# A change to a kernel

A Trainium2 kernel in Tile. Each change is traced through the code before it is run; then its result is given, and at the end why.

## The inputs

From the reference program:

~~~python
D_MODEL = 1024
BATCH = 1
SEQ = 2048
DEPTH = 1
HEAD_DIM = 64
RWKV_HEADS = 8
RWKV_DIM = RWKV_HEADS * HEAD_DIM
LORA_W = 64
LORA_A = 64
LORA_G = 128
RWKV_COLS = 3 * RWKV_DIM + LORA_W + LORA_A + LORA_G
ATTN_PATTERNS = ((128, 1), (512, 4), (2048, 16))
ATTN_HEADS_PER_GROUP = 4
ATTN_HEADS = ATTN_HEADS_PER_GROUP * len(ATTN_PATTERNS)
ATTN_DIM = ATTN_HEADS * HEAD_DIM
ATTN_COLS = 3 * ATTN_DIM
ATTN_OUT_DIM = ATTN_HEADS_PER_GROUP * HEAD_DIM
ROT_DIM = HEAD_DIM // 4
ROPE_THETA = 500000.0
N_BRANCH = 2
IN_COLS = RWKV_COLS + ATTN_COLS + N_BRANCH * D_MODEL
MOE_GROUPS = 4
EXPERTS_PER_GROUP = 8
N_EXPERTS = MOE_GROUPS * EXPERTS_PER_GROUP
TOP_K_INNER = 2
D_EXPERT = D_MODEL // 2
MOE_BLOCK = 128
NORM_EPS = 1e-6
GN_EPS = 64e-5
kernel_name = 'hybrid_rwkv7_dilated_attn_hier_moe'
~~~

The reference program's inputs, by name, type and shape:

~~~text
x: float32 [1, 2048, 1024]
positions: int32 [1, 2048]
norm1_g: float32 [1, 1024]
w_in: float32 [1, 1024, 6144]
mu_prev: float32 [1, 1792]
mu_next: float32 [1, 1792]
w_decay0: float32 [1, 2, 512]
w_decay_up: float32 [1, 2, 64, 512]
a_gate0: float32 [1, 2, 512]
a_gate_up: float32 [1, 2, 64, 512]
g_up: float32 [1, 128, 512]
k_k: float32 [1, 512]
k_a: float32 [1, 512]
r_k: float32 [1, 8, 64]
gn_w: float32 [1, 512]
gn_b: float32 [1, 512]
w_rwkv_out: float32 [1, 512, 1024]
q_norm_g: float32 [1, 64]
k_norm_g: float32 [1, 64]
w_attn_out: float32 [1, 256, 1024]
b_merge: float32 [1, 2, 1024]
w_out: float32 [1, 1024, 1024]
norm2_g: float32 [1, 1024]
w_router_group: float32 [1, 1024, 4]
b_router_group: float32 [1, 4]
w_router_expert: float32 [1, 1024, 32]
b_router_expert: float32 [1, 32]
w_gate: float32 [1, 32, 1024, 512]
w_up: float32 [1, 32, 1024, 512]
w_down: float32 [1, 32, 512, 1024]
~~~

## The kernel

This version passes the check below. Parts that the changes do not touch are left out, as marked.

~~~python
import math
from contextlib import ExitStack
from itertools import chain
import concourse.bass as bass
import concourse.tile as tile
from concourse import mybir
from concourse._compat import with_exitstack
F32 = mybir.dt.float32
F32R = mybir.dt.float32r
I32 = mybir.dt.int32
U32 = mybir.dt.uint32
AF = mybir.ActivationFunctionType
OP = mybir.AluOpType
AX = mybir.AxisListType
PSUM = bass.MemoryType.PSUM
DRAM = bass.MemoryType.DRAM
T = 2048
D = 1024
KT = D // 128
NT = T // 128
H = 8
N = 64
HD = H * N
CH = 32
RC = 1792
AC = 2304
AH = 4
NE = 32
DE = 512
EPS = 1e-6
GN_EPS = 64e-5
CS = 11
FILL_PREP, FILL_FIRST, FILL_STEP, FILL_INV, FILL_LAST = 4, 6.5, (3.1, 3.1, 3.1), 6.5, 2.5
@with_exitstack
def hybrid_layer_kernel(ctx, tc, x, positions, norm1_g, w_in, mu_prev, mu_next, w_decay0, w_decay_up, a_gate0,
# ... lines 36 to 39 left out
    V, S, G, PE = nc.vector, nc.scalar, nc.gpsimd, nc.tensor
    ctx.enter_context(nc.allow_low_precision("float32r parts of an exact float32 split"))
    counter = [0]
    def mk(pool, shape, dt, tag=None, **kw):
        counter[0] += 1
        return pool.tile(shape, dt, tag=tag or f"u{counter[0]}", name=f"{tag or 'u'}_{counter[0]}", **kw)
    def pool(name, bufs=1, space=None, stack=None, **kw):
        if space is not None:
            kw["space"] = space
        return (stack or ctx).enter_context(tc.tile_pool(name=name, bufs=bufs, **kw))
    dram = pool("dram", space=DRAM)
    def scratch(name, shape, dt=F32):
        return mk(dram, shape, dt, tag=name)
# ... lines 53 to 64 left out
    inv_d = scratch("inv_d", [H, T])
    bon_d = scratch("bon_d", [2, H, T])
    cst = pool("cst")
    ident = mk(cst, [128, 128], F32, "ident")
# ... lines 69 to 72 left out
    P = mk(sxp, [128, 72], F32, "prmT")
    DP = mk(sxp, [128, 64], F32, "drv")
# ... lines 75 to 78 left out
    def rsqrt(pl, y, v, shape, tag):
        t = mk(pl, shape, F32, tag)
        V.tensor_scalar(y.bitcast(I32), v.bitcast(I32), 1, None, op0=OP.logical_shift_right)
        V.tensor_scalar(y.bitcast(I32), y.bitcast(I32), -1, 0x5F3759DF, op0=OP.mult, op1=OP.add)
        for _ in range(3):
            V.tensor_tensor(t, y, y, op=OP.mult)
            V.scalar_tensor_tensor(t, t, -0.5, v, op0=OP.mult, op1=OP.mult)
            V.scalar_tensor_tensor(y, t, 1.5, y, op0=OP.add, op1=OP.mult)
    hp2 = pool("hp2", 1, None, stS, side="right")
    wp2 = pool("wp2", 1, None, stS, side="right")
    NRAW, NWH = 2, 5
# ... lines 90 to 92 left out
    def by_residue(ap):
        return ap.rearrange("p (j m) -> p j m", j=4)
    def natural(ap):
        return ap.rearrange("p (m j) -> p j m", j=4)
    def quarter(pl, tag, **kw):
        return [mk(pl, [128, 2, 2, 512], F32R, tag + (str(a) if not kw else ""), **kw) for a in range(4)]
    def columns(c, a):
        raw = mk(wp2, [128, KT // 2, 128], F32, "raw2", bufs=NRAW)
        (nc.sync if c % 2 else nc.scalar).dma_start(raw, winT[:, 4 * a:4 * a + 4, c * 128:(c + 1) * 128])
        wh = mk(wp2, [128, 2, KT // 2, 128], F32R, "wh2", bufs=NWH)
        S.activation(wh[:, 0], raw, AF.Copy)
        V.tensor_tensor(wh[:, 1], raw, wh[:, 0], op=OP.subtract)
        return wh
    def parameters(pl):
        prow = mk(pl, [72, 128], F32, "prow", bufs=1)
        r0 = 0
        for ap, n in ((mu_prev[0].rearrange("(c p) -> c p", p=128), 14),
                      (mu_next[0].rearrange("(c p) -> c p", p=128), 14),
                      (w_decay0[0].rearrange("d (c p) -> (d c) p", p=128), 8),
                      (a_gate0[0].rearrange("d (c p) -> (d c) p", p=128), 8),
                      (k_k[0].rearrange("(c p) -> c p", p=128), 4),
                      (k_a[0].rearrange("(c p) -> c p", p=128), 4),
# ... lines 115 to 128 left out
    with ExitStack() as st:
# ... lines 130 to 137 left out
        with ExitStack() as s1:
# ... lines 139 to 144 left out
            for f in range(2):
                pg = mk(ps1, [128, 512], F32, "tp")
                PE.matmul(pg, grow[:, D:], grow[:, f * 512:(f + 1) * 512], start=True, stop=True)
                V.tensor_copy(g1[:, f * 512:(f + 1) * 512], pg)
            for i2 in range(NT // 2):
                q, j0 = i2 // 2, i2 % 2 * 2
                if i2 == 6:
                    s0.close()
                    hq.append(quarter(pool("hT3", 1, None, st), "hq3"))
                if i2 == 1:
                    parameters(xp)
                if i2 in (2, 3):
                    first.append(columns(4, i2 - 2))
                xt = mk(xa if i2 < 6 else xp, [128, 2, D], F32, "xt")
                ss = mk(xp, [128, 2], F32, "ss")
# ... lines 160 to 169 left out
                for k2 in range(KT // 2):
# ... lines 171 to 175 left out
                    hv = hq[q][k2][:, :, :, j0 * 128:j0 * 128 + 256]
                    S.activation(hv[:, :, 0], pt, AF.Copy)
                    V.tensor_tensor(hv[:, :, 1], pt, hv[:, :, 0], op=OP.subtract)
        with ExitStack() as s1:
# ... lines 180 to 214 left out
        def normalise(pr):
            for i4 in range(4):
                ts_ = slice(i4 * 512, (i4 + 1) * 512)
                kr = mk(up, [128, 512], F32, "vs", bufs=2)
                nc.sync.dma_start(kr, rkk_d[4 + pr, :, ts_])
                ib = mk(up, [128, 512], F32, "vs", bufs=2)
                for e in range(2):
                    nc.scalar.dma_start(ib[e * 64:(e + 1) * 64],
                                        inv_d[2 * pr + e:2 * pr + e + 1, ts_].to_broadcast([64, 512]))
                V.scalar_tensor_tensor(kr, ib, P[:, 44 + pr:45 + pr], kr, op0=OP.mult, op1=OP.mult)
                nc.sync.dma_start(rkk_d[8 + pr, :, ts_], kr)
        for n_, c in enumerate([4, 5, 6, 7, 12, 13, 0, 1, 2, 3, 8, 9, 10, 11]):
            whs = [columns(c, a) for a in range(2)] if n_ else first
            u = mk(upu, [128, T + 2], F32, "u", bufs=2)
            V.memset(u[:, 0:1], 0.0)
            V.memset(u[:, T + 1:T + 2], 0.0)
            for q in range(4):
                pp = mk(ps2, [128, 512], F32, "pp", bufs=3)
                n = 0
                for k in range(KT):
                    for a, b in ((0, 0), (0, 1), (1, 0)):
                        PE.matmul(pp, whs[k // 4][:, a, k % 4], hq[q][k // 2][:, k % 2, b], start=n == 0,
                                  stop=n == 3 * KT - 1)
                        n += 1
                S.activation(natural(u[:, 1 + q * 512:1 + (q + 1) * 512]), by_residue(pp), AF.Copy)
            dst = sx if c == 12 else mk(up, [128, T], F32, "m")
            S.activation(dst, u[:, 1:T + 1], AF.Copy, scale=DP[:, c:c + 1])
            V.scalar_tensor_tensor(dst, u[:, 0:T], P[:, c:c + 1], dst, op0=OP.mult, op1=OP.add)
            V.scalar_tensor_tensor(dst, u[:, 2:T + 2], P[:, 14 + c:15 + c], dst, op0=OP.mult, op1=OP.add)
            if c < 8:
                nc.sync.dma_start(rkk_d[c], dst)
            if 4 <= c < 8:
                pr = c - 4
                S.activation(u[:, 0:T], dst, AF.Square, scale=P[:, 44 + pr:45 + pr])
                for i in range(NT):
                    o = ssq[:, :128].rearrange("p (h i) -> p h i", h=H)[:, 2 * pr:2 * pr + 2, i]
                    PE.matmul(o, u[:, i * 128:(i + 1) * 128], blk, start=True, stop=True)
            elif 8 <= c < 12:
                for i4 in range(4):
# ... lines 254 to 257 left out
                    vs = mk(up, [128, 512], F32, "vs", bufs=2)
                    S.activation(vs, pt, AF.Copy)
                    nc.sync.dma_start(v_d.rearrange("(i p) f -> p i f", p=128)[:, i4 * 4:i4 * 4 + 4,
                                                                              (c - 8) * 128:(c - 7) * 128],
# ... lines 262 to 264 left out
            elif c == 13:
                S.activation(dst, dst, AF.Tanh, scale=0.5)
                V.tensor_scalar(dst, dst, 0.5, 0.5, op0=OP.mult, op1=OP.add)
                nc.sync.dma_start(sg_d, dst)
# ... lines 269 to 282 left out
                normalise(n_ - 5)
    NC = T // CH
    stB = ctx.enter_context(ExitStack())
    sc = pool("scan", 1, None, stB)
    wk = pool("wk", 1, None, stB)
    WC = mk(sc, [128, NC, H], F32, "WC")
    qrow = mk(wk, [40, 128], F32, "Zs")
    for d in range(2):
        ds_ = slice(d * 64, d * 64 + 64)
        nc.sync.dma_start(qrow[0:8, ds_], w_decay0[0, d].rearrange("(h n) -> h n", n=N))
        nc.sync.dma_start(qrow[8:16, ds_], a_gate0[0, d].rearrange("(h n) -> h n", n=N))
        nc.sync.dma_start(qrow[16:24, ds_], k_a[0].rearrange("(h n) -> h n", n=N))
        nc.sync.dma_start(qrow[24:32, ds_], k_a[0].rearrange("(h n) -> h n", n=N))
        nc.sync.dma_start(qrow[32:40, ds_], r_k[0])
    Q = mk(sc, [128, 40], F32, "Q")
    upw = mk(sc, [128, 2, HD], F32, "upw")
    nc.sync.dma_start(upw[0:64], w_decay_up[0].rearrange("d p c -> p d c"))
    nc.sync.dma_start(upw[64:128], a_gate_up[0].rearrange("d p c -> p d c"))
    msk = mk(sc, [128, 2, 64], F32, "msk")
    V.memset(msk, 1.0)
    for d in range(2):
        sg = -1 if d == 0 else 1
        for r in range(2):
            blk32 = msk[0:32, d, r * 32:(r + 1) * 32]
            G.affine_select(blk32, blk32, pattern=[[-sg, 32]], compare_op=OP.is_ge, fill=0.0, base=r - 1,
                            channel_multiplier=sg)
    for p in range(1, 4):
        V.tensor_copy(msk[p * 32:(p + 1) * 32], msk[0:32])
    rst = mk(sc, [128, 512], F32, "rst")
    V.memset(rst, 1.0)
    V.memset(rst[:, 0:512:CH], 0.0)
    dirc = mk(sc, [128, 4], F32, "dirc")
    CDEC = -0.5 * math.exp(-0.5)
    for d in range(2):
        for c, vals in enumerate(((1.0, -1.0), (CDEC, -CDEC), (0.0, -1.0), (-1.0, 0.0))):
            V.memset(dirc[d * 64:d * 64 + 64, c:c + 1], vals[d])
    sgn, dec, mA, mB = (dirc[:, c:c + 1] for c in range(4))
    psA = pool("psA", 1, PSUM, stB)
    pq = mk(psA, [128, 512], F32, "pre", bufs=2)
    PE.transpose(pq[:, :40], qrow, ident[:40, :40])
    V.tensor_scalar(Q[:, 0:16], pq[:, 0:16], 0.5, None, op0=OP.mult)
    V.tensor_scalar(Q[:, 16:24], pq[:, 16:24], -0.5, 1.0, op0=OP.mult, op1=OP.add)
    V.tensor_scalar(Q[:, 24:32], pq[:, 24:32], 0.5, None, op0=OP.mult)
    V.tensor_copy(Q[:, 32:40], pq[:, 32:40])
    rkb = mk(sc, [128, H, 32], F32, "rkb")
    V.memset(rkb, 0.0)
    for h in range(H):
        V.tensor_scalar(rkb[:, h, 0:2], blk, Q[:, 32 + h:33 + h], None, op0=OP.mult)
    AR, BT, UV = {}, {}, {}
    MR = [mk(sc, [128, 3, 2, H, 64], F32, f"M{d}") for d in range(2)]
    rkk = rkk_d.rearrange("(w a) (e n) t -> n w a e t", w=3, e=2)
    fl = "p a b -> p (a b)"
    def load_v(i):
        uv = UV[i] = mk(sc, [128, 4, HD], F32, "uv", bufs=2)
        vc = v_d.rearrange("(c s) f -> c s f", s=CH)
        for j in range(4 * i, 4 * i + 4):
            for d, c in enumerate((j, NC - 1 - j)):
                p = c % 2 * 64
                nc.sync.dma_start(uv[p + 32:p + 64, j % 4], vc[c])
    def add_v(i, d):
        uv, M = UV[i], MR[d][:, i % 3]
        pa = mk(psA, [128, 2, H // 2, N], F32, "pre", bufs=2)
        for s in range(4):
            c = s if d == 0 else 3 - s
            for h in range(H):
                p, o = c % 2 * 64, c % 2 * 64 + h % 2 * 32
                PE.matmul(pa[o:o + 32, s // 2, h // 2], M[p + 32:p + 64, c // 2, h, 0:CH],
                          uv[p + 32:p + 64, s, h * N:(h + 1) * N], start=True, stop=True)
        for p in range(2):
            s = p if d == 0 else 1 - p
            for e in range(2):
                o = p * 64 + e * 32
                S.activation(uv[p * 64:p * 64 + 32, s::2].rearrange("p s (h e n) -> p s h e n", e=2, n=N)[:, :, :, e],
                             pa[o:o + 32], AF.Copy)
    def prep(i, hh):
        ti = (i, NT - 1 - i)
        tk = [slice(t * 128, (t + 1) * 128) for t in ti]
        ld = mk(wk, [128, 3, 4, 128], F32, "ld", bufs=1)
        for d in range(2):
            for w in range(3):
                nc.sync.dma_start(ld[d * 64:(d + 1) * 64, w].rearrange("n (a e) t -> n a e t", e=2),
                                  rkk[:, w, 2 * hh:2 * hh + 2, :, tk[d]])
        r, k, kk = (ld[:, w] for w in range(3))
        t = [mk(wk, [128, 4, 128], F32, f"t{m}") for m in range(2)]
        for m in range(2):
            z = mk(psA, [128, 4, 128], F32, "pre", bufs=2)
            for h4 in range(4):
                h = hh * 4 + h4
                for d in range(2):
                    PE.matmul(z[d * 64:(d + 1) * 64, h4], upw[m * 64:(m + 1) * 64, d, h * 64:(h + 1) * 64],
                              sx[m * 64:(m + 1) * 64, tk[d]], start=True, stop=True)
            for h4 in range(4):
                o = 8 * m + hh * 4 + h4
                S.activation(t[m][:, h4], z[:, h4], AF.Tanh, scale=0.5, bias=Q[:, o:o + 1])
            yield
        lw, ta = t
        V.tensor_scalar(lw, lw, 1.0, dec, op0=OP.add, op1=OP.mult)
        cs = mk(wk, [128, 4, 128], F32, "cs")
        V.tensor_tensor_scan(cs.rearrange(fl), rst, lw.rearrange(fl), 0.0, op0=OP.mult, op1=OP.add)
        wa = mk(wk, [128, 4, 128], F32, "wa")
        V.scalar_tensor_tensor(wa, lw, mB, cs, op0=OP.mult, op1=OP.add)
        S.activation(wa, wa, AF.Exp)
        V.scalar_tensor_tensor(lw, lw, mA, cs, op0=OP.mult, op1=OP.add)
        wi = mk(wk, [128, 4, 128], F32, "wi")
        S.activation(wi, lw, AF.Exp, scale=-1.0)
        S.activation(lw, lw, AF.Exp)
        hs = slice(hh * 4, hh * 4 + 4)
        S.activation(WC[0:64, 4 * i:4 * i + 4, hs].rearrange("p c h -> p h c"), cs[0:64, :, CH - 1::CH], AF.Exp)
        for c in range(4):
            j = 4 * i + 2 - c
            if j >= 0:
                S.activation(WC[64:128, j, hs], cs[64:128, :, c * CH + CH - 1], AF.Exp, scale=-1.0)
        yield
        kf = mk(wk, [128, 4, 128], F32, "cs")
        for h4 in range(4):
            h = hh * 4 + h4
            S.activation(kf[:, h4], ta[:, h4], AF.Identity, scale=Q[:, 24 + h:25 + h], bias=Q[:, 16 + h:17 + h])
        V.tensor_scalar(ta, ta, 1.0, -0.5, op0=OP.add, op1=OP.mult)
        V.tensor_tensor(kf, kf, k, op=OP.mult)
        ar = AR[i, hh] = mk(sc, [128, 4, 4, 64], F32, "ar", bufs=6)
        bt = BT[i, hh] = mk(sc, [128, 2, 4, 128], F32, "bt", bufs=6)
        bk = mk(wk, [128, 4, 4, 64], F32, "bk")
        def q4(ap):
            return ap.rearrange("p a (c t) -> p a c t", t=CH)
        V.tensor_tensor(bk[:, :, :, CH:], q4(kf), q4(wi), op=OP.mult)
        G.tensor_tensor(kf, kf, r, op=OP.mult)
        G.tensor_tensor(ta, ta, kk, op=OP.mult)
        V.tensor_tensor(bk[:, :, :, :CH], q4(ta), q4(wi), op=OP.mult)
        V.tensor_tensor(ar[:, :, :, :CH], q4(kk), q4(wa), op=OP.mult)
        V.tensor_tensor(ar[:, :, :, CH:], q4(r), q4(lw), op=OP.mult)
        yield
        for cp in range(2):
            pt = mk(psA, [128, 4, 128], F32, "pre", bufs=2)
            for h4 in range(4):
                PE.transpose(pt[:, h4], bk[:, h4, 2 * cp:2 * cp + 2].rearrange("p c x -> p (c x)"), ident)
            S.activation(bt[:, cp], pt, AF.Copy)
        for d in range(2):
            yield
            pm = mk(psA, [128, 2, 4, 64], F32, "pre", bufs=2)
            for cp in range(2):
                for h4 in range(4):
                    for p in range(2):
                        c = 2 * cp + p
                        PE.matmul(pm[p * 64:(p + 1) * 64, cp, h4], bk[d * 64:(d + 1) * 64, h4, c],
                                  ar[d * 64:(d + 1) * 64, h4, c], start=True, stop=True)
            V.tensor_tensor(MR[d][:, i % 3, :, hs], pm, msk[:, d, None, None, :].to_broadcast([128, 2, 4, 64]),
                            op=OP.mult)
        yield
        pb = mk(psA, [128, 4, 128], F32, "pre", bufs=2)
        for h4 in range(4):
            PE.matmul(pb[h4 * 32:(h4 + 1) * 32, 0], rkb[:, hh * 4 + h4], kf[:, h4], start=True, stop=True)
        bs = mk(wk, [128, 128], F32, "bs")
        S.activation(bs, pb[:, 0], AF.Copy)
        for d in range(2):
            nc.sync.dma_start(bon_d[d, hs, tk[d]], bs[d:128:32])
    def invert(jj):
        X = mk(wk, [128, CH, CH], F32, "bk")
        views = []
        lo, hi = sorted(((2 * jj) % 3, (2 * jj + 1) % 3))
        for d in range(2):
            M = MR[d][:, lo:hi + 1:hi - lo].rearrange("p i c h x -> p i (c h) x")
            for p in range(2):
                g = (2 * d + p) * 32
                src = M[p * 64:p * 64 + 32, :, :, 0:CH].rearrange("p i q t -> p t i q")
                xv = X[g:g + 32] if d == 1 else X[g:g + 32].rearrange("p x y -> p y x")
                xv = xv.rearrange("p t (i q) -> p t i q", i=2)
                V.transpose(xv, src)
                views.append((src, xv))
        L = mk(wk, [128, CH - CS, CH], F32, "ld", bufs=1)
        S.activation(L, X[:, CS:], AF.Copy)
        V.memset(X.rearrange("p a b -> p (a b)")[:, 0:CH * CH:CH + 1], 1.0)
        tmps = [mk(wk, [128, 512], F32, tag) for tag in ("Zs", "Ys")]
        for m in range(1, CH - 1):
            a = CH - 1 - m
            for eng, tmp, c0, c1 in ((V, tmps[0], 0, min(CS, m)), (G, tmps[1], CS, m)):
                n = c1 - c0
                if n <= 0:
                    continue
                col = X[:, m:m + 1, m + 1:] if m < CS or c0 else L[:, m - CS:m - CS + 1, m + 1:]
                tv = tmp[:, :n * a].rearrange("p (n a) -> p n a", a=a)
                eng.tensor_tensor(tv, col.to_broadcast([128, n, a]), X[:, c0:c1, m:m + 1].to_broadcast([128, n, a]),
                                  op=OP.mult)
                eng.tensor_tensor(X[:, c0:c1, m + 1:], X[:, c0:c1, m + 1:], tv, op=OP.add)
            if m % 5 == 0:
                yield
        for src, xv in views:
            V.transpose(src, xv)
    St = mk(sc, [128, H, 64], F32, "St", bufs=2)
    V.memset(St, 0.0)
    def step(j, between):
        nonlocal St
        last = j == NC - 1
        i = j // 4
        if j:
            V.tensor_tensor(St, St, WC[:, j - 1, :, None].to_broadcast([128, H, 64]), op=OP.mult)
        ZY = mk(psA, [128, 512], F32, "ZY", bufs=2)
        cc = (j, NC - 1 - j)
        info = []
        for d, c in enumerate(cc):
            info.append((slice(d * 64, d * 64 + 64), d, c % 4, (c % 2) * 64, c // 2 % 2, MR[d][:, i % 3]))
        uv = UV[i][:, j % 4]
        for h in range(H if j else 0):
            o = slice(h * 64, h * 64 + 64)
            for ds_, d, c4, b, qc, M in info:
                PE.matmul(ZY[b:b + 64, o], AR[i, h // 4][ds_, h % 4, c4], St[ds_, h], start=h == 0, stop=False,
                          skip_group_check=True)
        Zs = mk(wk, [128, 512], F32, "Zs")
        if j:
            V.tensor_tensor(Zs, ZY, uv, op=OP.add)
        else:
            V.tensor_copy(Zs, uv)
        between(0)
        Up = [mk(psA, [128, H // 2, 64], F32, t) for t in ("Up", "Sp")]
        for h in range(H):
            o = slice(h * 64, h * 64 + 64)
            for ds_, d, c4, b, qc, M in info:
                PE.matmul(Up[d][b + h % 2 * 32:b + h % 2 * 32 + 32, h // 2], M[b:b + 32, qc, h, 0:CH], Zs[b:b + 32, o],
                          start=True, stop=True)
        for ds_, d, c4, b, qc, M in info:
            uh = uv[b:b + 32].rearrange("p (h e n) -> p h e n", e=2, n=N)
            for e in range(2):
                if d == 0:
                    V.tensor_copy(uh[:, :, e], Up[d][b + e * 32:b + e * 32 + 32])
                else:
                    S.activation(uh[:, :, e], Up[d][b + e * 32:b + e * 32 + 32], AF.Copy)
        between(1)
        if not last:
            Sp = mk(psA, [128, H, 64], F32, "Sp")
            for h in range(H):
                o = slice(h * 64, h * 64 + 64)
                for ds_, d, c4, b, qc, M in info:
                    PE.matmul(Sp[ds_, h], BT[i, h // 4][b:b + 64, qc, h % 4, ds_], uv[b:b + 64, o], start=True,
                              stop=True)
            Sn = mk(sc, [128, H, 64], F32, "St", bufs=2)
            V.tensor_tensor(Sn, Sp, St, op=OP.add)
            St = Sn
        for h in range(H):
            o = slice(h * 64, h * 64 + 64)
            for ds_, d, c4, b, qc, M in info:
                PE.matmul(ZY[b + 32:b + 64, o], M[b:b + 64, qc, h, CH:], uv[b:b + 64, o], start=j + h == 0, stop=True,
                          skip_group_check=True)
        Ys = mk(wk, [128, 512], F32, "Ys")
        if j:
            S.activation(Ys, ZY, AF.Copy)
        for ds_, d, c4, b, *_ in info:
            if j == 0:
                S.activation(Ys[b + 32:b + 64], ZY[b + 32:b + 64], AF.Copy)
            nc.sync.dma_start(y_d[d, cc[d] * CH:(cc[d] + 1) * CH], Ys[b + 32:b + 64])
        between(2)
    ap = pool("ap", 2, None, stB)
    psD = pool("psD", 2, PSUM, stB)
    gq = mk(ap, [128, 2, N], F32, "gq", bufs=1)
    for w, gn in enumerate((q_norm_g, k_norm_g)):
        nc.sync.dma_start(gq[:, w], gn[0:1, :].to_broadcast([128, N]))
    V.tensor_scalar(gq[:, 0], gq[:, 0], N ** -0.5, None, op0=OP.mult)
    winh = w_in[0].rearrange("(a k p) c -> a p k c", a=4, p=128)
    def store(g, q, w, qs):
        cs_ = slice(w * 256, w * 256 + 256)
        if g == 0:
            nc.sync.dma_start(qkv_d[0].rearrange("(q m j) f -> q m j f", q=4, j=4)[q, :, :, cs_], qs)
        elif g == 1:
            nc.sync.dma_start(qkv_d[1].rearrange("(j q m) f -> q m j f", q=4, j=4)[q, :, :, cs_], qs)
        else:
            v5 = qkv_d[2].rearrange("(e j q p) f -> q e p j f", q=4, e=4, j=4)
            for e in range(4):
                nc.sync.dma_start(v5[q, e, :, :, cs_], qs[e::4])
    def lhs(j, tl, k, part):
        return tl[k // 2][:, k % 2, part, 128 * j:128 * j + 128]
    def panel_piece(c0, a):
        raw = mk(wp2, [128, 2, 256], F32, "raw2", bufs=NRAW)
        nc.sync.dma_start(raw, winh[a, :, :, c0:c0 + 256])
        wh = mk(wp2, [128, 2, 2, 256], F32R, "wh2", bufs=NWH)
        S.activation(wh[:, 0], raw, AF.Copy)
        V.tensor_tensor(wh[:, 1], raw, wh[:, 0], op=OP.subtract)
        return wh
    def finish(g, q, w, qs):
        if w < 2:
            q16 = qs.rearrange("p j (h n) -> p (j h) n", n=N)
            sv = mk(ap, [128, 16], F32, "sv2")
            for i8 in (slice(0, 8), slice(8, 16)):
                sq = mk(ap, [128, 8, N], F32, "sq", bufs=1)
                S.activation(sq, q16[:, i8], AF.Square)
# ... lines 565 to 581 left out
    PASS = ((0, 0), (0, 1), (1, 0))
    def dense():
# ... lines 584 to 587 left out
        wt = [panel_piece(todo[0][3], a) for a in range(4)]
        for n, (q, g, w, c0) in enumerate(todo):
            last = g == 3 and w == 7
            piecewise = last or q and g + w == 0
# ... lines 592 to 596 left out
            pp = {}
            for u, (e, k) in enumerate(order):
                wk_ = wt[k // 2][:, :, k % 2]
                if e not in pp:
                    pp[e] = mk(psD, [128, 512], F32, "dn")
                if g < 3:
                    for j in range(2):
                        for m, (a, b) in enumerate(PASS):
                            PE.matmul(pp[e][:, j * 256:(j + 1) * 256], lhs(2 * e + j, hk, k, a), wk_[:, b],
                                      start=k + j + m == 0, stop=k + j + m == KT + 2, skip_group_check=True)
                else:
                    for m, (a, b) in enumerate(PASS):
                        PE.matmul(pp[e], wk_[:, a, e * 128:e * 128 + 128], hk[k // 2][:, k % 2, b],
                                  start=k + m == 0, stop=k + m == KT + 1)
                if k == KT - 1:
                    if g < 3:
                        S.activation(qs[:, 2 * e:2 * e + 2], pp[e].rearrange("p (j c) -> p j c", j=2), AF.Copy)
                        if e:
                            finish(g, q, w, qs)
                    else:
                        gs = mk(ap, [128, 512], F32, "gs", bufs=1)
                        ct = 2 * w + e
                        S.activation(natural(gs), by_residue(pp[e]), AF.Tanh, scale=0.5, bias=DP[:, 38 + ct:39 + ct])
                        nc.sync.dma_start(g_d[ct, :, q * 512:(q + 1) * 512], gs)
                if last and u % 4 == 3 and q < 3:
# ... lines 622 to 624 left out
                if u in free and n + 1 < len(todo):
                    nxt.append(panel_piece(todo[n + 1][3], free[u]))
                yield
            wt = nxt
    dn = dense()
    owed = [0]
    def fill(n):
        owed[0] += n
        while owed[0] >= 1:
            owed[0] -= 1
            next(dn, None)
    def mixed(gens, n):
        for g in gens:
            for _ in g:
                fill(n)
            fill(n)
# ... lines 641 to 647 left out
        more = jj < T // 256 - 1
# ... lines 649 to 652 left out
            def between(n):
                next(side, None)
                fill(FILL_STEP[n] if more else FILL_LAST)
# ... lines 656 to 667 left out
    for _ in dn:
# ... lines 669 to 671 left out
    REST = [32 if s == 0 else 0 if s % 2 == 0 else 64 if s < 8 else 32 for s in range(NE)]
    CAP = 128 + max(REST)
    NB = 32
    rt = pool("route", 1)
    OVS = mk(rt, [128, 2, NT], F32, "OVS")
    IDX1 = mk(rt, [128, NE], I32, "IDX1")
    IDX2 = mk(rt, [64, NE], I32, "IDX2")
    RK = mk(rt, [128, 2, NT], F32, "RK")
    EID = mk(rt, [128, 2, NT], F32, "EID")
# ... lines 681 to 687 left out
    TOK = mk(rt, [128, NT], F32, "TOK")
    TW = mk(rt, [128, 2, NT, 2], F32, "TW")
    BE = mk(rt, [1, NB], I32, "BE")
    NOV = mk(rt, [1, 1], I32, "NOV")
    EOF = mk(rt, [1, NE], I32, "EOF")
    rnk = mk(rt, [2 * NE, 1], F32, "rnk")
    io = mk(rt, [128, CAP], F32, "io")
    G.iota(io, pattern=[[1, CAP]], base=0, channel_multiplier=0, allow_small_or_imprecise_dtypes=True)
    G.iota(TOK, pattern=[[128, NT]], base=0, channel_multiplier=1, allow_small_or_imprecise_dtypes=True)
    tri = mk(rt, [128, 128], F32, "tri")
    V.memset(tri, 1.0)
    G.affine_select(tri, tri, pattern=[[1, 128]], compare_op=OP.is_ge, fill=0.0, base=-1, channel_multiplier=-1)
    one = mk(rt, [128, 128], F32, "one")
# ... lines 701 to 719 left out
    at = pool("at", 1, None, stC)
# ... lines 721 to 731 left out
    for g in (2, 1, 0):
# ... lines 733 to 736 left out
        for i0 in range(0, NT, nb):
            first, end = (max(i0 - 1, 0), min(i0 + nb + 1, NT)) if g == 0 else (i0, i0 + nb)
            QK = mk(at, [128, 4, 512], F32, "QK", bufs=2)
            for i in range(first, end):
# ... lines 741 to 744 left out
                for c in range(own, 4):
                    PE.transpose(pt[:, c], raw[:, c * 128:(c + 1) * 128], ident)
                S.activation(QK[:, own:, (i - first) * 128:(i - first + 1) * 128], pt[:, own:], AF.Copy)
            for i in range(i0, i0 + nb):
                lo = i // n_sub * n_sub
                hi = lo + n_sub
                m = 1 if i == lo else 2 if i == hi - 1 else 0
                li = i - first
                own = slice(li * 128, li * 128 + 128)
                bA, bC = 2 * li - (i > lo), 2 * li + 1 + (i < hi - 1)
                v0 = mk(at, [128, 256], F32, "v0", bufs=4)
# ... lines 756 to 761 left out
                for e in range(2):
                    es = slice(e * 64, e * 64 + 64)
                    pS = mk(psC, [128, 2, 256], F32, "s")
                    for a in range(2):
                        qT = QK[es, a, own]
                        kT = QK[es, 2 + a].rearrange("p (b s) -> p b s", s=64)
                        if g < 2:
# ... lines 769 to 813 left out
    def split_T(dst, src, nk, ps, tag):
        for k in range(nk):
            pt = mk(ps, [128, 256], F32, tag)
            for j in range(2):
                PE.transpose(pt[:, j * 128:(j + 1) * 128], src[:, j, k * 128:(k + 1) * 128], ident)
            S.activation(dst[:, k, 0], pt, AF.Copy)
            V.tensor_tensor(dst[:, k, 1], pt, dst[:, k, 0], op=OP.subtract)
# ... lines 821 to 826 left out
        V.tensor_tensor(y0, y0, y1, op=OP.add)
        yh = y0.rearrange("p j (h n) -> p (j h) n", n=N)
        mu = mk(yb, [128, 16], F32, "mu")
        V.tensor_reduce(mu, yh, axis=AX.X, op=OP.add)
# ... lines 831 to 863 left out
    YT, OT = {}, {}
    for _ in rwkv(0, psC, "tq"):
        pass
    def weights(name, ap, kt):
        res = []
        for k in range(kt):
            raw = mk(at, [128, D], F32, "wst")
            nc.sync.dma_start(raw, ap[k * 128:(k + 1) * 128])
            wh = mk(w5, [128, 2, D], F32R, f"{name}{k}")
            S.activation(wh[:, 0], raw, AF.Copy)
            V.tensor_tensor(wh[:, 1], raw, wh[:, 0], op=OP.subtract)
            res.append(wh)
        return res
# ... lines 877 to 882 left out
    def onehot(val, n, tag):
        mx = mk(y5, [128, 2], F32, tag + "m")
        V.tensor_reduce(mx, val, axis=AX.X, op=OP.max)
        oh = mk(y5, [128, 2, n], F32, tag + "o")
        V.tensor_tensor(oh, val, mx[:, :, None].to_broadcast([128, 2, n]), op=OP.is_equal)
        V.tensor_tensor(oh, oh, desc[:, None, 0:n].to_broadcast([128, 2, n]), op=OP.mult)
        m2 = mk(y5, [128, 2], F32, tag + "x")
        V.tensor_reduce(m2, oh, axis=AX.X, op=OP.max)
        V.tensor_tensor(oh, oh, m2[:, :, None].to_broadcast([128, 2, n]), op=OP.is_equal)
        return mx, oh
    def route(q, LG):
        tiles = slice(2 * q, 2 * q + 2)
# ... lines 895 to 901 left out
        V.tensor_reduce(gp, ex, axis=AX.X, op=OP.add)
# ... lines 903 to 905 left out
        V.tensor_tensor(pk, el, gb, op=OP.mult)
# ... lines 907 to 911 left out
        V.tensor_tensor(m2, m2, m1, op=OP.subtract)
        S.activation(m2, m2, AF.Exp)
        V.tensor_scalar(m1, m2, 1.0, None, op0=OP.add)
# ... lines 915 to 919 left out
        OH = mk(y5, [128, 3, 2, 4, 8], F32, "OH")
# ... lines 921 to 940 left out
        for k in range(2):
            OW = mk(y5, [128, 2, 2, NE], F32, "OW")
# ... lines 943 to 948 left out
        V.tensor_tensor(ts, ts, pk2, op=OP.add)
# ... lines 950 to 961 left out
        V.tensor_tensor(sm, sm, wg, op=OP.mult)
# ... lines 963 to 995 left out
    def residual(xr, mT, f):
        fs = slice(f * 512, f * 512 + 512)
        px = mk(psE, [128, 512], F32, "px")
        n = 0
        for k in range(KT):
            for a, b in PASS:
                PE.matmul(px, mT[:, k, a], wO[k][:, b, fs], start=n == 0, stop=n == 3 * KT - 1)
                n += 1
        V.scalar_tensor_tensor(xr[:, fs], px, 0.5, xr[:, fs], op0=OP.mult, op1=OP.add)
    def norm2(i, xr):
        nc.sync.dma_start(x2_d[i * 128:(i + 1) * 128], xr)
        h2 = mk(y5, [128, D], F32, "h2")
        s2 = mk(y5, [128, 1], F32, "s2")
        S.activation(h2, xr, AF.Square, accum_out=s2)
        V.tensor_scalar(s2, s2, 1.0 / D, EPS, op0=OP.mult, op1=OP.add)
        r2 = mk(y5, [128, 1], F32, "r2")
        rsqrt(y5, r2, s2, [128, 1], "rt2")
        V.scalar_tensor_tensor(h2, xr, r2, g2, op0=OP.mult, op1=OP.mult)
        nc.sync.dma_start(h2_d[i * 128:(i + 1) * 128], h2)
        return h2
# ... lines 1016 to 1029 left out
        V.tensor_tensor(lg, pl, br, op=OP.add)
    def tail(q, LG, h2):
        yield from logits(h2, LG[:, 1])
        yield
        yield from route(q, LG)
    for _ in attn(0):
        pass
    late = iter(())
    for q in range(8):
# ... lines 1039 to 1044 left out
        LG = mk(y5, [128, 2, 36], F32, "LG", bufs=2)
# ... lines 1046 to 1054 left out
        for _ in late:
# ... lines 1056 to 1060 left out
        for _ in logits(h2, LG[:, 0]):
# ... lines 1062 to 1064 left out
        for _ in chain(nA, nR):
            pass
        late = tail(q, LG, norm2(2 * q + 1, xr[1]))
    for _ in late:
# ... lines 1069 to 1073 left out
    V.tensor_tensor(kc, key, idn2, op=OP.mult)
    kcol = mk(y5, [2 * NE, 1], F32, "kcol")
    V.tensor_reduce(kcol, kc, axis=AX.X, op=OP.add)
    V.tensor_scalar(kc, key, kcol, None, op0=OP.is_gt)
    V.tensor_reduce(rnk, kc, axis=AX.X, op=OP.add)
    order = mk(y5, [2 * NE, 2, NE], F32, "OH")
    V.tensor_scalar(order, byrank, rnk, None, op0=OP.is_equal)
# ... lines 1081 to 1097 left out
    def expert(e):
        return slice(e, e + 1) if isinstance(e, int) else bass.ds(e, 1)
    def piece(wsrc, e, a, kt, c, eng=V):
        raw = mk(rw, [128, kt, c], F32, "raw")
        nc.sync.dma_start(raw, wsrc[0, expert(e)].rearrange("o (a k p) c -> a p (o k) c", a=2, p=128)[a])
        wh = mk(sw, [128, 2, kt, c], F32R, "wh")
        for k in range(0, kt, kt // 2):
            ks = slice(k, k + kt // 2)
            S.activation(wh[:, 0, ks], raw[:, ks], AF.Copy)
            eng.tensor_tensor(wh[:, 1, ks], raw[:, ks], wh[:, 0, ks], op=OP.subtract)
        return raw, wh
    def load_gu(e, eng=V):
        return [piece(w, e, a, 4, 512, eng) for a in range(2) for w in (w_gate, w_up)]
    def load_dn(e):
        return [piece(w_down, e, a, 2, 1024) for a in range(2)]
    wgu = load_gu(0, G)
    def overflow_list():
        cap = mk(xw, [NE, 1], F32, "cap")
        V.tensor_scalar(cap, rnk[0:NE], 4.0, 32.0, op0=OP.is_lt, op1=OP.mult)
        cp = mk(xw, [NE, 2], F32, "cp")
# ... lines 1118 to 1121 left out
        V.tensor_scalar(cap, cap, 128.0, None, op0=OP.add)
# ... lines 1123 to 1129 left out
        V.tensor_tensor(left, base, caps, op=OP.subtract)
# ... lines 1131 to 1134 left out
        V.tensor_reduce(nb, ov, axis=AX.X, op=OP.add)
# ... lines 1136 to 1138 left out
        V.tensor_tensor(obase, oend, nb, op=OP.subtract)
        V.scalar_tensor_tensor(obase, obase, 128.0, caps, op0=OP.mult, op1=OP.subtract)
# ... lines 1141 to 1148 left out
        CP = mk(xw, [128, 2, NT], F32, "CP")
        for dst, row in ((OVS, obase), (CP, caps)):
# ... lines 1151 to 1155 left out
        V.tensor_tensor(OVS, OVS, RK, op=OP.add)
        V.tensor_tensor(CP, RK, CP, op=OP.is_ge)
        V.scalar_tensor_tensor(OVS, OVS, 1.0, CP, op0=OP.add, op1=OP.mult)
        V.tensor_scalar(OVS, OVS, -1.0, None, op0=OP.add)
    def add_rows(src, idx):
        G.indirect_dma_start(out=x2_d, out_offset=bass.IndirectOffsetOnAxis(ap=idx, axis=0), in_=src, in_offset=None,
                             bounds_check=T - 1, oob_is_err=False, compute_op=OP.add)
    def overflow(j, pl, pp):
        pi = mk(pp, [128, 2], F32, "tx", bufs=2)
        for i in range(NT):
            for k in range(2):
                rr = mk(pl, [128, 128], F32, "orr", bufs=3)
                V.tensor_scalar(rr, io[:, 0:128], j[:, k, i:i + 1], None, op0=OP.is_equal)
                PE.matmul(pi, rr, TW[:, k, i], start=i + k == 0, stop=i + k == NT)
        ix = mk(pl, [128, 1], I32, "oix")
        V.tensor_scalar(ix, pi[:, 0:1], float(T), None, op0=OP.add)
        wv = mk(pl, [128, 1], F32, "owv")
        V.tensor_copy(wv, pi[:, 1:2])
        return ix, wv
# ... lines 1175 to 1177 left out
        def rows(ix, n, tag):
            xg = mk(xw, [n, D], F32, tag, bufs=2)
            G.indirect_dma_start(out=xg, out_offset=None, in_=h2_d,
                                 in_offset=bass.IndirectOffsetOnAxis(ap=ix, axis=0))
            return xg
        def gather(e):
            n = REST[e]
            return rows(IDX1[:, e:e + 1], 128, "xg"), rows(IDX2[0:n, e:e + 1], n, "xg2") if n else None
        def turn(xg):
            xT = mk(xw, [128, 2, KT, 128], F32R, "xT")
            for a in range(2):
                pt = mk(psX, [128, 4, 128], F32, "tx", bufs=2)
                for k in range(4):
                    PE.transpose(pt[:, k], xg[:, (4 * a + k) * 128:(4 * a + k + 1) * 128], ident)
                S.activation(xT[:, 0, 4 * a:4 * a + 4], pt, AF.Copy)
                V.tensor_tensor(xT[:, 1, 4 * a:4 * a + 4], pt, xT[:, 0, 4 * a:4 * a + 4], op=OP.subtract)
            return xT
        def turn2(xg2):
            n = xg2.shape[0]
            pt = mk(psX, [128, KT, n], F32, "tx", bufs=2)
            for k in range(KT):
                PE.transpose(pt[:, k], xg2[:, k * 128:(k + 1) * 128], ident[:n, :n])
            xT2 = mk(xw, [128, KT, n], F32, "xT2", bufs=2)
            S.activation(xT2, pt, AF.Copy)
            return xT2
# ... lines 1203 to 1286 left out
            def between():
                nonlocal xT2
                if e < NE - 1 and REST[e + 1]:
                    xT2 = turn2(gn[1])
# ... lines 1291 to 1353 left out
_INS = ['x', 'positions', 'norm1_g', 'w_in', 'mu_prev', 'mu_next', 'w_decay0', 'w_decay_up', 'a_gate0', 'a_gate_up',
# ... lines 1355 to 1357 left out
_OUTS = [((1, 2048, 1024), 'float32')]
def kernel(**inputs):
# ... lines 1360 to 1366 left out
    for name in _INS:
        a = _np.ascontiguousarray(inputs[name])
        arrays[f"in_{name}_dram"] = a
        args.append(nc.dram_tensor(f"in_{name}_dram", a.shape, _mybir.dt.from_np(a.dtype), kind="ExternalInput").ap())
    for i, (shape, dtype) in enumerate(_OUTS):
        dt = _mybir.dt.from_np(_np.dtype(dtype))
        args.append(nc.dram_tensor(f"out_{i}_dram", shape, dt, kind="ExternalOutput").ap())
# ... lines 1374 to 1378 left out
~~~

## The check

Each version is built for the chip and then run in the instruction-level simulator with its race detector on. The run must end, and the outputs must be finite and agree with the reference within bounds. A version can fail by a data race, a semaphore race, a deadlock, NaN or inf, wrong values, a read of memory that it has not written, or a refusal by the build. The simulator fills memory that was never written with NaN and refuses most reads of bytes that still belong to an earlier tile. Tile gives a tile its slot at its first write; tiles of one tag take their slots in the order in which the code first writes them, while other ready work may be reordered; a deadlock over slots is found when the kernel is built.

## Change 1, to the kernel above

~~~diff
--- before.py
+++ after.py
@@ -289,8 +289,10 @@
     qrow = mk(wk, [40, 128], F32, "Zs")
     for d in range(2):
         ds_ = slice(d * 64, d * 64 + 64)
-        nc.sync.dma_start(qrow[0:8, ds_], w_decay0[0, d].rearrange("(h n) -> h n", n=N))
-        nc.sync.dma_start(qrow[8:16, ds_], a_gate0[0, d].rearrange("(h n) -> h n", n=N))
+        for e in range(2):
+            es = slice(e * 4, e * 4 + 4)
+            nc.sync.dma_start(qrow[e * 4:e * 4 + 4, ds_], w_decay0[0, d ^ e].rearrange("(h n) -> h n", n=N)[es])
+            nc.sync.dma_start(qrow[8 + e * 4:12 + e * 4, ds_], a_gate0[0, d ^ e].rearrange("(h n) -> h n", n=N)[es])
         nc.sync.dma_start(qrow[16:24, ds_], k_a[0].rearrange("(h n) -> h n", n=N))
         nc.sync.dma_start(qrow[24:32, ds_], k_a[0].rearrange("(h n) -> h n", n=N))
         nc.sync.dma_start(qrow[32:40, ds_], r_k[0])
@@ -311,12 +313,12 @@
     rst = mk(sc, [128, 512], F32, "rst")
     V.memset(rst, 1.0)
     V.memset(rst[:, 0:512:CH], 0.0)
-    dirc = mk(sc, [128, 4], F32, "dirc")
+    dirc = mk(sc, [128, 2, 3], F32, "dirc")
     CDEC = -0.5 * math.exp(-0.5)
-    for d in range(2):
-        for c, vals in enumerate(((1.0, -1.0), (CDEC, -CDEC), (0.0, -1.0), (-1.0, 0.0))):
-            V.memset(dirc[d * 64:d * 64 + 64, c:c + 1], vals[d])
-    sgn, dec, mA, mB = (dirc[:, c:c + 1] for c in range(4))
+    for e in range(2):
+        for d in range(2):
+            for c, vals in enumerate(((CDEC, -CDEC), (0.0, -1.0), (-1.0, 0.0))):
+                V.memset(dirc[(d ^ e) * 64:(d ^ e) * 64 + 64, e, c:c + 1], vals[d])
     psA = pool("psA", 1, PSUM, stB)
     pq = mk(psA, [128, 512], F32, "pre", bufs=2)
     PE.transpose(pq[:, :40], qrow, ident[:40, :40])
@@ -356,11 +358,13 @@
                              pa[o:o + 32], AF.Copy)
     def prep(i, hh):
         ti = (i, NT - 1 - i)
+        dec, mA, mB = (dirc[:, hh, c:c + 1] for c in range(3))
+        half = [slice((d ^ hh) * 64, (d ^ hh) * 64 + 64) for d in range(2)]
         tk = [slice(t * 128, (t + 1) * 128) for t in ti]
         ld = mk(wk, [128, 3, 4, 128], F32, "ld", bufs=1)
         for d in range(2):
             for w in range(3):
-                nc.sync.dma_start(ld[d * 64:(d + 1) * 64, w].rearrange("n (a e) t -> n a e t", e=2),
+                nc.sync.dma_start(ld[half[d], w].rearrange("n (a e) t -> n a e t", e=2),
                                   rkk[:, w, 2 * hh:2 * hh + 2, :, tk[d]])
         r, k, kk = (ld[:, w] for w in range(3))
         t = [mk(wk, [128, 4, 128], F32, f"t{m}") for m in range(2)]
@@ -369,7 +373,7 @@
             for h4 in range(4):
                 h = hh * 4 + h4
                 for d in range(2):
-                    PE.matmul(z[d * 64:(d + 1) * 64, h4], upw[m * 64:(m + 1) * 64, d, h * 64:(h + 1) * 64],
+                    PE.matmul(z[half[d], h4], upw[m * 64:(m + 1) * 64, d, h * 64:(h + 1) * 64],
                               sx[m * 64:(m + 1) * 64, tk[d]], start=True, stop=True)
             for h4 in range(4):
                 o = 8 * m + hh * 4 + h4
@@ -387,11 +391,11 @@
         S.activation(wi, lw, AF.Exp, scale=-1.0)
         S.activation(lw, lw, AF.Exp)
         hs = slice(hh * 4, hh * 4 + 4)
-        S.activation(WC[0:64, 4 * i:4 * i + 4, hs].rearrange("p c h -> p h c"), cs[0:64, :, CH - 1::CH], AF.Exp)
+        S.activation(WC[half[0], 4 * i:4 * i + 4, hs].rearrange("p c h -> p h c"), cs[half[0], :, CH - 1::CH], AF.Exp)
         for c in range(4):
             j = 4 * i + 2 - c
             if j >= 0:
-                S.activation(WC[64:128, j, hs], cs[64:128, :, c * CH + CH - 1], AF.Exp, scale=-1.0)
+                S.activation(WC[half[1], j, hs], cs[half[1], :, c * CH + CH - 1], AF.Exp, scale=-1.0)
         yield
         kf = mk(wk, [128, 4, 128], F32, "cs")
         for h4 in range(4):
@@ -416,17 +420,20 @@
             for h4 in range(4):
                 PE.transpose(pt[:, h4], bk[:, h4, 2 * cp:2 * cp + 2].rearrange("p c x -> p (c x)"), ident)
             S.activation(bt[:, cp], pt, AF.Copy)
+        yield
+        pm = [mk(psA, [128, 2, 4, 64], F32, "pre", bufs=2) for _ in range(2)]
+        for cp in range(2):
+            for h4 in range(4):
+                for p in range(2):
+                    c = 2 * cp + p
+                    for d in range(2):
+                        PE.matmul(pm[d][p * 64:(p + 1) * 64, cp, h4], bk[half[d], h4, c], ar[half[d], h4, c], start=True,
+                                  stop=True)
         for d in range(2):
-            yield
-            pm = mk(psA, [128, 2, 4, 64], F32, "pre", bufs=2)
-            for cp in range(2):
-                for h4 in range(4):
-                    for p in range(2):
-                        c = 2 * cp + p
-                        PE.matmul(pm[p * 64:(p + 1) * 64, cp, h4], bk[d * 64:(d + 1) * 64, h4, c],
-                                  ar[d * 64:(d + 1) * 64, h4, c], start=True, stop=True)
-            V.tensor_tensor(MR[d][:, i % 3, :, hs], pm, msk[:, d, None, None, :].to_broadcast([128, 2, 4, 64]),
+            V.tensor_tensor(MR[d][:, i % 3, :, hs], pm[d], msk[:, d, None, None, :].to_broadcast([128, 2, 4, 64]),
                             op=OP.mult)
+            if d == 0:
+                yield
         yield
         pb = mk(psA, [128, 4, 128], F32, "pre", bufs=2)
         for h4 in range(4):
@@ -434,7 +441,7 @@
         bs = mk(wk, [128, 128], F32, "bs")
         S.activation(bs, pb[:, 0], AF.Copy)
         for d in range(2):
-            nc.sync.dma_start(bon_d[d, hs, tk[d]], bs[d:128:32])
+            nc.sync.dma_start(bon_d[d, hs, tk[d]], bs[d ^ hh:128:32])
     def invert(jj):
         X = mk(wk, [128, CH, CH], F32, "bk")
         views = []
@@ -475,30 +482,32 @@
         i = j // 4
         if j:
             V.tensor_tensor(St, St, WC[:, j - 1, :, None].to_broadcast([128, H, 64]), op=OP.mult)
-        ZY = mk(psA, [128, 512], F32, "ZY", bufs=2)
+        ZY = mk(psA, [128, 2, 8, 64], F32, "ZY")[:, :, 0:4]
+        SU = mk(psA, [128, 2, 2, 4, 64], F32, "SU")
+        Up = [SU[:, d, 1] for d in range(2)]
         cc = (j, NC - 1 - j)
         info = []
         for d, c in enumerate(cc):
-            info.append((slice(d * 64, d * 64 + 64), d, c % 4, (c % 2) * 64, c // 2 % 2, MR[d][:, i % 3]))
+            info.append((d, c % 4, (c % 2) * 64, c // 2 % 2, MR[d][:, i % 3]))
+        sides = [(h, (slice((n[0] ^ e) * 64, (n[0] ^ e) * 64 + 64), *n)) for g in range(4) for e in range(2)
+                 for h in (4 * e + g,) for n in info]
         uv = UV[i][:, j % 4]
-        for h in range(H if j else 0):
-            o = slice(h * 64, h * 64 + 64)
-            for ds_, d, c4, b, qc, M in info:
-                PE.matmul(ZY[b:b + 64, o], AR[i, h // 4][ds_, h % 4, c4], St[ds_, h], start=h == 0, stop=False,
-                          skip_group_check=True)
+        for h, (ds_, d, c4, b, qc, M) in sides if j else ():
+            PE.matmul(ZY[b:b + 64, h // 4, h % 4], AR[i, h // 4][ds_, h % 4, c4], St[ds_, h], start=h % 4 == 0, stop=False,
+                      skip_group_check=True)
         Zs = mk(wk, [128, 512], F32, "Zs")
         if j:
-            V.tensor_tensor(Zs, ZY, uv, op=OP.add)
+            V.tensor_tensor(Zs.rearrange("p (e f) -> p e f", e=2), ZY.rearrange("p e h n -> p e (h n)"),
+                            uv.rearrange("p (e f) -> p e f", e=2), op=OP.add)
         else:
             V.tensor_copy(Zs, uv)
         between(0)
-        Up = [mk(psA, [128, H // 2, 64], F32, t) for t in ("Up", "Sp")]
         for h in range(H):
             o = slice(h * 64, h * 64 + 64)
-            for ds_, d, c4, b, qc, M in info:
+            for d, c4, b, qc, M in info:
                 PE.matmul(Up[d][b + h % 2 * 32:b + h % 2 * 32 + 32, h // 2], M[b:b + 32, qc, h, 0:CH], Zs[b:b + 32, o],
                           start=True, stop=True)
-        for ds_, d, c4, b, qc, M in info:
+        for d, c4, b, qc, M in info:
             uh = uv[b:b + 32].rearrange("p (h e n) -> p h e n", e=2, n=N)
             for e in range(2):
                 if d == 0:
@@ -507,26 +516,26 @@
                     S.activation(uh[:, :, e], Up[d][b + e * 32:b + e * 32 + 32], AF.Copy)
         between(1)
         if not last:
-            Sp = mk(psA, [128, H, 64], F32, "Sp")
-            for h in range(H):
+            for h, (ds_, d, c4, b, qc, M) in sides:
                 o = slice(h * 64, h * 64 + 64)
-                for ds_, d, c4, b, qc, M in info:
-                    PE.matmul(Sp[ds_, h], BT[i, h // 4][b:b + 64, qc, h % 4, ds_], uv[b:b + 64, o], start=True,
-                              stop=True)
+                PE.matmul(SU[ds_, h // 4, 0, h % 4], BT[i, h // 4][b:b + 64, qc, h % 4, ds_], uv[b:b + 64, o], start=True,
+                          stop=True)
             Sn = mk(sc, [128, H, 64], F32, "St", bufs=2)
-            V.tensor_tensor(Sn, Sp, St, op=OP.add)
+            V.tensor_tensor(Sn.rearrange("p (e h) i -> p e (h i)", e=2), SU[:, :, 0].rearrange("p e h i -> p e (h i)"),
+                            St.rearrange("p (e h) i -> p e (h i)", e=2), op=OP.add)
             St = Sn
         for h in range(H):
             o = slice(h * 64, h * 64 + 64)
-            for ds_, d, c4, b, qc, M in info:
-                PE.matmul(ZY[b + 32:b + 64, o], M[b:b + 64, qc, h, CH:], uv[b:b + 64, o], start=j + h == 0, stop=True,
-                          skip_group_check=True)
+            for d, c4, b, qc, M in info:
+                PE.matmul(ZY[b + 32:b + 64, h // 4, h % 4], M[b:b + 64, qc, h, CH:], uv[b:b + 64, o],
+                          start=j + h % 4 == 0, stop=True, skip_group_check=True)
         Ys = mk(wk, [128, 512], F32, "Ys")
         if j:
-            S.activation(Ys, ZY, AF.Copy)
-        for ds_, d, c4, b, *_ in info:
+            S.activation(Ys.rearrange("p (e f) -> p e f", e=2), ZY.rearrange("p e h n -> p e (h n)"), AF.Copy)
+        for d, c4, b, *_ in info:
             if j == 0:
-                S.activation(Ys[b + 32:b + 64], ZY[b + 32:b + 64], AF.Copy)
+                S.activation(Ys[b + 32:b + 64].rearrange("p (e f) -> p e f", e=2),
+                             ZY[b + 32:b + 64].rearrange("p e h n -> p e (h n)"), AF.Copy)
             nc.sync.dma_start(y_d[d, cc[d] * CH:(cc[d] + 1) * CH], Ys[b + 32:b + 64])
         between(2)
     ap = pool("ap", 2, None, stB)
~~~

### Trace

1. Hunks in order.
- `qrow` rows 0:8 and 8:16 load in two head groups from direction `d ^ e`.
- `dirc` becomes [128,2,3], written per (half, e); `sgn` is dropped.
- `prep`: `half[d]` = partitions (d^hh)·64 for `ld`, `z`, `WC`; `dec, mA, mB` from `dirc[:, hh]`.
- `pm`: two live tiles of tag "pre" (bufs=2), matmuls interleaved over d; `bon_d` reads `bs[d ^ hh::32]`.
- `step`: "ZY" becomes one two-bank tile with bufs 1; "Up" and "Sp" merge into the two-bank tile "SU"; `sides` reorders the matmuls; start flags use `h % 4`; the adds and copies get 3-D views.

2. PSUM space. Old psA: pre 2 + ZY 2 + Up 1 + Sp 1 = 6 banks. New: pre 2; ZY 2·8·64·4 B = 4096 B = 2 banks; SU 2·2·4·64·4 B = 4096 B = 2 banks. Sum 6, plus psD 2 = 8, unchanged. The SBUF tile `dirc` grows by 8 B a partition.

3. Layout of `Q`. `qrow[e*4:e*4+4, ds_]` holds direction d^e, so after the transpose partition half p, head group e holds direction p^e. In `prep`, direction d sits on half d^hh, where `Q[:, o]` holds (d^hh)^hh = d. All rows 0:16 and both column halves are written. `k_a` and `r_k` are equal on both halves. `dirc[(d^e) half, e]` gets `vals[d]`, covering all 128×2×3 entries. `sgn` has no use in the printed lines; lines 641–667 are left out and not guessed.

4. `WC` and `St`. `WC[half[0], 4i:4i+4, hs]` is forward, `WC[half[1], j, hs]` backward. In `step`, `ds_` = (d^e)·64 with e = h//4 = hh, so `St[ds_, h]` shares its half with `WC[..., h]` for the same direction. The index sets per direction are the old ones. `AR[i, h//4][ds_]` and the columns `ds_` of `BT` (transposed partitions of `bk`) follow the same map.

5. `z` matmuls: rows m·64 for both d, the output halves swap for hh=1. One row tile per `z` tile, single start/stop matmuls, so cleared bits lose nothing.

6. `pm`. Can two "pre" slots be held at once? The previous tiles, `pt` of cp=0 and cp=1, are released by `S.activation(bt[:, cp], pt, ...)`, traced before. Between the writes and the read of `pm[1]` lies one `yield`. In old code "pre" had no live tile at a yield. If `add_v` or another `prep` allocates "pre" there, `pm[0]` has already been read, so one slot frees; a `prep` of another generator would run whole in `mixed`'s sequential loop. A second allocation would need `pm[1]`'s slot: `add_v` takes one `pa` per call, so two calls leave the second waiting for the first `pa`, released by its ACT copies, which need nothing from `pm[1]`. No cycle appears. Row tiles `half[0]`, `half[1]` write different tiles, hence different banks. The yield count is old 2+1, new 1+1+1: the same.

7. `bon_d`. `pb` rows h4·32+{0,1} come from `rkb[:, h, 0:2]` built from `blk`, which serves as a per-half selector in the `ssq` matmul. Row index is the half, so direction d is row d^hh. `bs[1:128:32]` was already a used form for d=1.

8. ZY accumulation. b = (c%2)·64 with c = j and 63−j, so the two directions have opposite b. Order in `sides` for g=0: (h0,d0), (h0,d1), (h4,d0), (h4,d1), then g=1 with h1, h5. Bank = h//4, quadrants from b. The Trainium skill, "PSUM — Partial Sum Buffer", states that a first matmul clears bits over its bank × written quadrants. With `start=h % 4 == 0`, each (bank, half) gets exactly one start, and it is the first write there: bank 0/d0 by h0, bank 0/d1 by h0, bank 1 by h4. Later heads find clear bits and overwrite. The second group at j>0 has `start=j + h % 4 == 0` false and adds onto set bits in partitions b+32:b+64. At j=0 precedence gives j + (h%4), true for h=0 and h=4, one per bank, before h1..3 and h5..7. At j=0 only b+32:b+64 is copied out. Flattened (e, h, n) equals old column h·64+n. The `(h n)` merge of `[:, :, 0:4]` is contiguous, 256 elements, with e stepping one bank inside the tile's row.

9. Row tiles into ZY. Bank 0 receives rows 0:64 (d0) into partitions b0 and rows 64:128 (d1) into the other half: different row tiles, one bank, different quadrants. The same page's measured error is for one bank × quadrant. For fixed (bank, half), d and e are fixed, so the row tile is fixed in group one. Group two writes quadrant b+32 from rows b:b+64, which may differ from `ds_`; it depends on `uv`, produced from `Zs`, which read ZY after group one completed. Ordered.

10. SU: Up. `Up[d]` = bank d, columns 256:512, shape [128,4,64] as before. Rows b:b+32 fixed per d, so one row tile per bank. DVE reads bank 0, ACT bank 1, each on partitions b:b+64.

11. SU: state products. `SU[ds_, h//4, 0, h%4]`: bank e, half d^e, columns 0:256, rows b_d. Each (bank, half) has one d, hence one row tile. All four pairs × 4 heads are written, so `SU[:, :, 0]` is fully written before the add, and its (e,h,i) order matches `St`. Clearing bits harms nothing: no accumulation in SU.

12. Do the state matmuls collide with the Up evacuation? (h0,d0) writes bank 0 and reads `uv[b:b+64]`, written by both DVE copies of bank 0. (h0,d1) writes bank 0, reads ACT's `uv`; it follows (h0,d0) on PE. (h4,d0) writes bank 1, which ACT read. The remaining cover is Tile's bank tracking, which serialises same-bank pairs of two engines within one tensor, and SU is one tensor. The same tracking holds bank 0 writes behind DVE's e=1 copy.

13. Up against state writes from another row tile. At j=0, Up[0] writes bank 0, partitions 0:64, rows 0:32; the state write (h0,d0) hits the same partitions from rows 0:64. At odd j, Up[0] writes 64:128, and (h0,d1) writes there from rows 0:64. These state writes wait on the engine reads of Up, which waited on the Up matmuls' completion, so they do not overlap.

14. Slots with bufs 1. ZY of step j+1 is first written after `S.activation(Ys, ZY)` of step j; SU after the `Sn` add of step j. Both readers are traced earlier and depend on nothing later. `between` runs prep and dense work on other tags. At the last step SU holds only Up; its unwritten half is not read. `Zs` add and `Sn` add keep one PSUM input each.

15. Weighing. The half swap is consistent across `Q`, `dirc`, `WC`, `AR`, `BT`, `St` and `bon_d`; start flags match the banks; space is unchanged; no slot cycle follows. The riskiest new access is the state matmul into SU bank 1 while ACT evacuates `Up[1]`, closed by `SU = mk(psA, [128, 2, 2, 4, 64], F32, "SU")` being one tensor under bank tracking, with the `uv[b:b + 64, o]` read adding order. Next ranks the adjacent (h,d0)/(h,d1) row-tile pairs sharing a bank on different quadrants. The version is expected to pass.

Verdict before the run: it passes the check (chance of passing: 77 in 100).

### Result

The version passed the check. It also gave the right result on a Trainium2 chip.

## Why change 1 passed

A near version failed with a data race:

~~~text
PsumBankConflict: PSUM bank conflict (core 0): PE WRITE(Sp_612_4999) and the earlier PE WRITE(Sp_612_4999) both use PSUM bank 5, partitions 64-95, and nothing orders them: the earlier instruction is PE instruction #2916 and engine PE is only synchronized with PE instructions through #2902. PSUM collision: two Tensor Engine matmuls from different row tiles (stationary operands at SBUF partitions 64 and 0, tiling mode 64x64) write the same PSUM bank quadrant (partitions 64-127 and 64-127) without ordering. The PE array runs different row tiles of one tiling mode concurrently; on trn2 this is NRT error 1004 (PSUM_COLLISION) at 4 or more fp32 columns per matmul and silently wrong sums at 1-2 col [cut]
~~~

From that version to this one:

~~~diff
--- before.py
+++ after.py
@@ -483,5 +483,7 @@
         if j:
             V.tensor_tensor(St, St, WC[:, j - 1, :, None].to_broadcast([128, H, 64]), op=OP.mult)
-        ZY = mk(psA, [128, 512], F32, "ZY", bufs=2)
+        ZY = mk(psA, [128, 2, 8, 64], F32, "ZY")[:, :, 0:4]
+        SU = mk(psA, [128, 2, 2, 4, 64], F32, "SU")
+        Up = [SU[:, d, 1] for d in range(2)]
         cc = (j, NC - 1 - j)
         info = []
@@ -492,14 +494,13 @@
         uv = UV[i][:, j % 4]
         for h, (ds_, d, c4, b, qc, M) in sides if j else ():
-            o = slice(h * 64, h * 64 + 64)
-            PE.matmul(ZY[b:b + 64, o], AR[i, h // 4][ds_, h % 4, c4], St[ds_, h], start=h == 0, stop=False,
+            PE.matmul(ZY[b:b + 64, h // 4, h % 4], AR[i, h // 4][ds_, h % 4, c4], St[ds_, h], start=h % 4 == 0, stop=False,
                       skip_group_check=True)
         Zs = mk(wk, [128, 512], F32, "Zs")
         if j:
-            V.tensor_tensor(Zs, ZY, uv, op=OP.add)
+            V.tensor_tensor(Zs.rearrange("p (e f) -> p e f", e=2), ZY.rearrange("p e h n -> p e (h n)"),
+                            uv.rearrange("p (e f) -> p e f", e=2), op=OP.add)
         else:
             V.tensor_copy(Zs, uv)
         between(0)
-        Up = [mk(psA, [128, H // 2, 64], F32, t) for t in ("Up", "Sp")]
         for h in range(H):
             o = slice(h * 64, h * 64 + 64)
@@ -516,22 +517,24 @@
         between(1)
         if not last:
-            Sp = mk(psA, [128, H, 64], F32, "Sp")
             for h, (ds_, d, c4, b, qc, M) in sides:
                 o = slice(h * 64, h * 64 + 64)
-                PE.matmul(Sp[ds_, h], BT[i, h // 4][b:b + 64, qc, h % 4, ds_], uv[b:b + 64, o], start=True, stop=True)
+                PE.matmul(SU[ds_, h // 4, 0, h % 4], BT[i, h // 4][b:b + 64, qc, h % 4, ds_], uv[b:b + 64, o], start=True,
+                          stop=True)
             Sn = mk(sc, [128, H, 64], F32, "St", bufs=2)
-            V.tensor_tensor(Sn, Sp, St, op=OP.add)
+            V.tensor_tensor(Sn.rearrange("p (e h) i -> p e (h i)", e=2), SU[:, :, 0].rearrange("p e h i -> p e (h i)"),
+                            St.rearrange("p (e h) i -> p e (h i)", e=2), op=OP.add)
             St = Sn
         for h in range(H):
             o = slice(h * 64, h * 64 + 64)
             for d, c4, b, qc, M in info:
-                PE.matmul(ZY[b + 32:b + 64, o], M[b:b + 64, qc, h, CH:], uv[b:b + 64, o], start=j + h == 0, stop=True,
-                          skip_group_check=True)
+                PE.matmul(ZY[b + 32:b + 64, h // 4, h % 4], M[b:b + 64, qc, h, CH:], uv[b:b + 64, o],
+                          start=j + h % 4 == 0, stop=True, skip_group_check=True)
         Ys = mk(wk, [128, 512], F32, "Ys")
         if j:
-            S.activation(Ys, ZY, AF.Copy)
+            S.activation(Ys.rearrange("p (e f) -> p e f", e=2), ZY.rearrange("p e h n -> p e (h n)"), AF.Copy)
         for d, c4, b, *_ in info:
             if j == 0:
-                S.activation(Ys[b + 32:b + 64], ZY[b + 32:b + 64], AF.Copy)
+                S.activation(Ys[b + 32:b + 64].rearrange("p (e f) -> p e f", e=2),
+                             ZY[b + 32:b + 64].rearrange("p e h n -> p e (h n)"), AF.Copy)
             nc.sync.dma_start(y_d[d, cc[d] * CH:(cc[d] + 1) * CH], Ys[b + 32:b + 64])
         between(2)
~~~

The swap `(n[0] ^ e) * 64` puts direction d of head group e on half d^e, which is the output half of the state products, while their stationary rows stay at `b`, which d and j set.

In the near version all eight heads wrote one bank, `Sp[ds_, h]`. At j=0, (h0,d1) writes partitions 64:128 from rows 64:128, and the next matmul, (h4,d0), writes 64:128 from rows 0:64. This is likely the pair named: "stationary operands at SBUF partitions 64 and 0".

The message gives the rule: unordered matmuls from different row tiles of one tiling mode must not write one bank quadrant. The Trainium skill, "PSUM — Partial Sum Buffer", reports this measured per bank × quadrant, as the message has it, but also quotes AWS barring it for the whole bank. This version keeps two row tiles in different halves of a bank and ran right on the chip.

`SU[ds_, h // 4, 0, h % 4]` keeps it right. With bank e and half d^e, each pair has one d and so one row tile per step. The starting kernel had the same property because `ds_` depended on d alone.

The near `ZY[b:b + 64, o]` mixes row tiles in the same way from j=1 (not run). The index `h // 4` splits it, and `start=h % 4 == 0` gives each bank and half one start.

The trace in hindsight. Step 11 decided it: in the state products each (bank, half) of `SU` has one d, hence one row tile. Step 9 did the same for `ZY`.

Step 12 is false in "written by both DVE copies": (h0,d0) reads `uv[b:b + 64, o]`, columns 0:64, which only the e=0 copy writes.

Step 15 ranked the ACT read of `Up[1]` riskiest, while the near run failed on row tiles sharing a quadrant.

Step 3 is inexact in "lines 641–667 are left out": line 648 and lines 653–655 are printed, and they do not use `sgn`.

Steps 3, 6, 7 and 14 rested on left-out lines (`sgn`, the callers of `prep` and `add_v`, `blk`, `side`), and step 12 rested on Tile's bank tracking. The pass shows no slot cycle and no reported race there. The chip's right result covers the different-half pairs for that run.

To carry over. When a change makes the PSUM output half of back-to-back matmuls depend on a different index than the stationary rows, list (bank, quadrant, start row) for each matmul. Confirm that, within one tiling mode, every bank quadrant sees one row tile between explicit drains or waits that cover the earlier matmuls' completion.
